# A change to a kernel

A Trainium2 kernel in Tile. Each change is traced through the code before it is run; then its result is given, and at the end why.

## The inputs

From the reference program:

~~~python
D_MODEL = 1024
BATCH = 1
SEQ = 1024
DEPTH = 1
DEC_BATCH = 1
DEC_SEQ = 32
PAST_LEN = 512
CHUNK = 64
N_META = 16
Q_BLOCK = 128
N_GROUPS = 4
GROUP_W = D_MODEL // N_GROUPS
HEAD_DIM = 64
N_HEADS = GROUP_W // HEAD_DIM
LRU_BLOCKS = 4
LRU_BW = GROUP_W // LRU_BLOCKS
LRU_C = 8.0
CONV_W = 4
D_FF = 2816
FFN_CONV = 3
ALPHA = (2.0 * DEPTH) ** 0.25
BETA_INIT = (8.0 * DEPTH) ** -0.25
LN_EPS = 1e-5
RMS_EPS = 1e-6
IN_SPLITS = (GROUP_W, GROUP_W,
             GROUP_W, GROUP_W, GROUP_W, N_HEADS,
             GROUP_W, GROUP_W, GROUP_W,
             GROUP_W, GROUP_W, GROUP_W, N_HEADS, N_HEADS, GROUP_W)
D_IN = 12 * GROUP_W + 3 * N_HEADS
STATE_NAMES = ('lru_conv', 'lru_h', 'fox_k', 'fox_v', 'fox_logf', 'sb_k', 'sb_v', 'dn_conv', 'dn_S', 'ffn_conv')
kernel_name = 'hybrid_streaming_encoder_step'
_first_inputs = setup_inputs
_narrow_inputs = setup_inputs
~~~

The reference program's inputs, by name, type and shape:

~~~text
x_prompt: float32 [1, 1024, 1024]
x_sample: float32 [1, 32, 1024]
state_lru_conv: float32 [1, 1, 3, 256]
state_lru_h: float32 [1, 1, 256]
cache_fox_k: float32 [1, 1, 512, 4, 64]
cache_fox_v: float32 [1, 1, 512, 4, 64]
cache_fox_logf: float32 [1, 1, 512, 4]
cache_sb_k: float32 [1, 1, 512, 4, 64]
cache_sb_v: float32 [1, 1, 512, 4, 64]
state_dn_conv: float32 [1, 1, 3, 768]
state_dn_S: float32 [1, 1, 4, 64, 64]
state_ffn_conv: float32 [1, 1, 2, 2816]
meta_tokens: float32 [16, 1024]
ln_in_g: float32 [1024]
ln_in_b: float32 [1024]
w_in: float32 [1, 1024, 3084]
b_in: float32 [1, 3084]
lru_conv_w: float32 [1, 4, 256]
lru_conv_b: float32 [1, 256]
lru_w_a: float32 [1, 4, 64, 64]
lru_b_a: float32 [1, 256]
lru_w_x: float32 [1, 4, 64, 64]
lru_b_x: float32 [1, 256]
lru_lambda: float32 [1, 256]
dn_conv_w: float32 [1, 4, 768]
dn_a_log: float32 [1, 4]
dn_dt_bias: float32 [1, 4]
dn_norm_g: float32 [1, 64]
grp_norm_g: float32 [1, 3, 256]
w_o: float32 [1, 1024, 1024]
ln1_g: float32 [1, 1024]
ln1_b: float32 [1, 1024]
ffn_w_in: float32 [1, 1024, 5632]
ffn_conv_w: float32 [1, 3, 2816]
ffn_conv_b: float32 [1, 2816]
ffn_w_out: float32 [1, 2816, 1024]
ln2_g: float32 [1, 1024]
ln2_b: float32 [1, 1024]
~~~

## The kernel

This version passes the check below. Parts that the changes do not touch are left out, as marked.

~~~python
# ... lines 1 to 5 stand in the diff
F32 = mybir.dt.float32
F32R = mybir.dt.float32r
I32 = mybir.dt.int32
AF = mybir.ActivationFunctionType
OP = mybir.AluOpType
AX = mybir.AxisListType
P = 128
D = 1024
NS = 32
NM = 16
SEQ = 1024
T = NS + NM + SEQ
# ... lines 18 to 22 left out
ALPHA = 2.0 ** 0.25
LN_EPS = 1e-5
RMS_EPS = 1e-6
NEG = -1e30
UW = 1080
TB = [(0, 48)] + [(48 + 128 * i, 128) for i in range(8)]
# ... lines 29 to 34 left out
def AP(t, offset, ap):
    return bass.AP(tensor=t.tensor, offset=t.offset + offset, ap=ap)
class Gen:
    def __init__(self, tc, ins, outs, ctx):
# ... lines 39 to 44 stand in the diff
        self.wp = tp("wp", 2)
        self.tp = tp("tp", 2)
        self.hp = tp("hp", 1)
        self.pp = tp("pp", 2, space=bass.MemoryType.PSUM)
        self.dp = tp("dp", 1, space=bass.MemoryType.DRAM)
    def nm(self, s):
        self.n += 1
        return f"{s}_{self.n}"
    def C(self, shape, name, dt=F32):
        return self.cp.tile(shape, dt, name=name, tag=name)
    def U(self, name="u", dt=F32, w=UW):
        t = self.up.tile([P, UW], dt, name=self.nm(name), tag="U")
        return t if w == UW else t[:, :w]
    def S(self, shape, tag, bufs=2, dt=F32):
        return self.tp.tile(shape, dt, name=self.nm(tag), tag=tag, bufs=bufs)
    def H(self, name, w=384, dt=F32):
        return self.hp.tile([P, 384], dt, name=self.nm(name), tag="h1", bufs=NH1)[:, :w]
    def S1(self, name, n=256):
        return self.tp.tile([P, 256], F32, name=self.nm(name), tag="s1", bufs=NS1)[:, :n]
    def PS(self, name="ps"):
        return self.pp.tile([P, 512], F32, name=self.nm(name), tag="ps", bufs=2)
# ... lines 66 to 72 stand in the diff
        r = self.nc.scalar.activation(out, in_, f, bias=bias, scale=scale, **k)
        if f in TABLES["all"]:
            assert f in TABLES[self.tab], (f, self.tab)
# ... lines 76 to 81 stand in the diff
                               reason="activation table")
    def table(self, name):
        ld = self.nc.scalar.preload_act_table_set(name).ins
# ... lines 85 to 87 left out
    def tt(self, out, a, b, op, eng=None):
        return (eng or self.nc.vector).tensor_tensor(out, a, b, op)
    def ts(self, out, a, s1, s2, op0, op1=None, eng=None):
        eng = eng or self.nc.vector
        if op1 is None:
            return eng.tensor_scalar(out, a, s1, None, op0)
        return eng.tensor_scalar(out, a, s1, s2, op0, op1)
    def stt(self, out, a, s, b, op0, op1, eng=None):
        return (eng or self.nc.vector).scalar_tensor_tensor(out, a, s, b, op0, op1)
    def mm(self, out, l, r, start, stop):
        return self.nc.tensor.matmul(out, l, r, start=start, stop=stop)
# ... lines 99 to 101 left out
    def rsqrt(self, out, v, tmp, eng=None):
        self.act(tmp, v, AF.Ln)
        self.act(out, tmp, AF.Exp, scale=-0.5)
# ... lines 105 to 113 left out
        for _ in range(3):
# ... lines 115 to 117 left out
    def consts(self):
        nc, I = self.nc, self.I
# ... lines 120 to 145 left out
        self.ones = self.C([P, P], "ones")
# ... lines 147 to 156 left out
        def pack(rows, parts, extra=0):
# ... lines 158 to 165 left out
        ps = self.PS()
# ... lines 167 to 174 left out
        ps = self.PS()
# ... lines 176 to 180 left out
        ps = self.PS()
# ... lines 182 to 207 left out
    def ln_in(self):
        nc, I = self.nc, self.I
        self.hT = [[self.U("hh", F32R, T) for _ in range(8)], [self.U("hl", F32R, T) for _ in range(8)]]
        for ci, (c0, cw) in enumerate(CH):
# ... lines 212 to 222 left out
            for f in range(8):
# ... lines 224 to 230 left out
                hi, lo = self.hT[0][f][:, c0:c0 + cw], self.hT[1][f][:, c0:c0 + cw]
                nc.vector.tensor_copy(hi, hs[:, :cw])
                self.tt(lo, hs[:, :cw], hi.bitcast(F32), OP.subtract, nc.gpsimd)
    def normalise(self, x, n):
        nc = self.nc
        st = self.S([P, 2, 6], "bst", 3)
# ... lines 237 to 243 left out
    def split_w(self, src, ap, n, m):
        nc = self.nc
        w = n * m
        st = self.wp.tile([P, 512], F32, name=self.nm("wst"), tag="wst", bufs=NWS)[:, :w]
        hi = self.wp.tile([P, 512], F32R, name=self.nm("whi"), tag="whi", bufs=NWH)[:, :w]
        lo = self.wp.tile([P, 512], F32R, name=self.nm("wlo"), tag="wlo", bufs=NWH)[:, :w]
        nc.sync.dma_start(st.rearrange("p (k m) -> p k m", k=n), ap)
        self.act(hi, st, AF.Copy)
        self.tt(lo, st, hi.bitcast(F32), OP.subtract, nc.gpsimd)
        return hi, lo
    def load_w(self, src, ld, row, nk, col):
        H, L = [], []
        for k0 in range(0, nk, 4):
            n = min(4, nk - k0)
            hi, lo = self.split_w(src, AP(src, (row + P * k0) * ld + col, [[ld, P], [P * ld, n], [1, P]]), n, P)
            for i in range(n):
# ... lines 260 to 269 stand in the diff
            self.mm(ps[:, :cw], whi[k], xh[k][:, c0:c0 + cw], k == 0, False)
            self.mm(ps[:, :cw], whi[k], xl[k][:, c0:c0 + cw], False, False)
            self.mm(ps[:, :cw], wlo[k], xh[k][:, c0:c0 + cw], False, k == n - 1)
    def proj(self, c, evac):
        whi, wlo = self.load_w(self.I["w_in"], 3084, 0, 8, c)
        for ci, (c0, cw) in enumerate(CH):
            ps = self.MM()
            self.dense_chunk(ps, whi, wlo, self.hT[0], self.hT[1], c0, cw)
            evac(ps, ci, c0, cw)
    def proj_t(self, key):
        nc, I, O = self.nc, self.I, self.O
# ... lines 281 to 297 stand in the diff
        self.vd[key] = dr
        nx = w - 256
        if nx:
            ex = self.ex[key] = self.C([P, 9, nx], "ex" + key)
            nc.vector.memset(ex, 0.0)
        bias = self.H("bias_v", w)
        o = 0
        for c, k in pieces:
            nc.sync.dma_start(bias[:, o:o + k], AP(I["b_in"], c, [[0, P], [1, k]]))
            o += k
        for tb, (t0, n) in enumerate(TB):
            ps = self.MM()
            for k in range(8):
                xh, xl = self.hT[0][k][:, t0:t0 + n], self.hT[1][k][:, t0:t0 + n]
                wh, wl = hi[k // 4][:, k % 4, :], lo[k // 4][:, k % 4, :]
# ... lines 313 to 334 left out
    def evac_pad(self, dst, pad, ps, ci, c0, cw, bias=None, f=AF.Identity):
# ... lines 336 to 343 left out
        ps = self.PS()
# ... lines 345 to 354 left out
        ps = self.PS()
# ... lines 356 to 370 left out
        self.act(e, z, AF.Exp, scale=-1.0)
# ... lines 372 to 400 left out
    def lru(self):
        nc = self.nc
        G3 = [(0, 359), (359, 358), (717, 358)]
        L = LP
        hs, st = [], []
# ... lines 406 to 443 left out
        for f in range(2):
# ... lines 445 to 447 left out
            self.proj(C_LRU_G + P * f, lambda ps, ci, c0, cw: self.act(g[:, c0:c0 + cw], ps[:, :cw], AF.Gelu_apprx_tanh,
                                                                     bias=b))
# ... lines 450 to 453 left out
        ps = self.PS()
        for tb, (t0, n) in enumerate(TB):
# ... lines 456 to 479 left out
        x, e, g, eg, el, hb, be, hb2 = (t[:, i] for i in range(8))
# ... lines 481 to 486 left out
        self.act(e, e, AF.Exp, scale=-1.0)
        self.act(e, e, AF.Ln, bias=1.0)
# ... lines 489 to 497 left out
        ps = self.PS()
# ... lines 499 to 510 left out
        ps = self.PS()
        self.mm(ps[:, 0:72], self.ones, gi, True, True)
        self.dn_G = self.C([P, 9, 2, 2], "dnG")
# ... lines 514 to 518 left out
    def dn_conv(self, idx):
        nc = self.nc
        L = LP
# ... lines 522 to 542 left out
    def cols(self, y, tb):
        if tb == 0:
            return [(y[:, 0:32], 0, 32), (y[:, 35:51], 32, 16)]
        t0 = TB[tb][0] + 3
        return [(y[:, t0:t0 + P], 0, P)]
    def dn_norms(self, ys):
        nc = self.nc
        ps = self.PS()
# ... lines 551 to 566 left out
        self.ts(r[:, :, 0, :], r[:, :, 0, :], 0.125, None, OP.mult)
        self.dn_ri = r
    def dn_begin(self):
        nc = self.nc
        h4 = lambda s: s.rearrange("p (h d) -> p h d", h=4)
        t0 = self.U("dn0", F32, 1024)
        w0 = t0[:, 512:704].rearrange("p (i t) -> p i t", i=4)
        self.KT, self.VB, self.qgT, self.MA = [h4(t0[:48, 0:256])], [h4(t0[:48, 256:512])], [w0[:, 0:2]], [None]
        self.wT0, self.xe0, self.A0 = w0[:, 2:4], h4(t0[:48, 704:896]), h4(t0[:64, 896:1024])
        self.M0 = self.U("dnM0", F32, 1024)[:64].rearrange("p (u t) -> p u t", u=32)
        nc.gpsimd.memset(self.M0, 0.0)
# ... lines 578 to 583 stand in the diff
            self.qgT += self.dn_blocks("qg", (2, P), 256)
        if tb % 2 == 1:
            self.MA += self.dn_blocks("dnMA", (4, 2, 64), 512)
        m, le = (self.m32, 32) if tb == 0 else (self.m64, 64)
        gm, dm = (self.S1(x, 4 * le).rearrange("p (h t) -> p h t", h=4) for x in ("gm", "dm"))
        leb = m[2][:, None, :].to_broadcast([P, 4, le])
        self.tt(gm, self.dn_g[:, tb, :, None].to_broadcast([P, 4, le]), leb, OP.mult, nc.gpsimd)
        ps = self.PS()
        self.mm(ps[:, :4 * le], m[1], gm, True, True)
        self.act(dm, ps[:, :4 * le].rearrange("p (h t) -> p h t", h=4), AF.Exp)
        self.tt(dm, dm, leb, OP.mult, nc.gpsimd)
        pa = self.PW()
# ... lines 596 to 607 left out
        kb, qh, qg = (w[:, i] for i in range(3))
# ... lines 609 to 614 left out
        pt = self.PW()
# ... lines 616 to 622 left out
        self.act(fT[:, 0:4, :n], v[:, 0, :, :n], AF.Copy)
        self.act(fT[:, 4:6, :n], v[:, 1, 0:2, :n], AF.Copy)
        self.act(self.qgT[tb][:, :, :n], v[:, 1, 2:4, :n], AF.Copy)
        pm = self.PW()
        for pr in range(2):
            for e in range(2):
                r = slice(64 * e, 64 * e + 64)
                for c0, cn in self.dn_chunks(tb):
                    o = pm[c0:c0 + cn, e, P * pr:P * pr + P].rearrange("p (m t) -> p m t", m=2)[:, :, :cn]
                    self.mm(o, fT[r, 4 + pr, c0:c0 + cn], fT[r, 2 * pr:2 * pr + 2, c0:c0 + cn], True, True)
        pv = pm.rearrange("p e (a m t) -> p e a m t", a=4, m=2)
        he = lambda a: a.rearrange("p (a e) t -> p e a t", e=2)
        for e in range(2):
# ... lines 636 to 641 stand in the diff
                for mi, dst in ((0, self.M0[q, 0:4]), (1, self.A0[q])):
                    self.tt(he(dst)[:, e, :, :cn], pv[q, e, 0:2, mi, :cn], he(dm)[q, e, :, :cn], OP.mult)
    def dn_substitute(self, mu, np_):
        nc = self.nc
        x = self.U("mx", F32, 1024)[:np_]
# ... lines 647 to 650 left out
        for j in range(31):
            a, b = 31 - j, j + 1
            tv = tmp[:, :a * b].rearrange("p (i c) -> p i c", i=a)
            self.tt(tv, mu[:, j + 1:, j:j + 1].to_broadcast([np_, a, b]),
# ... lines 655 to 657 left out
    def dn_wu(self, tb, e, r64):
# ... lines 659 to 662 left out
        kt, vb = self.KT[tb][:n], self.VB[tb][:n]
        self.tt(ke[:n], kt, bc(self.dn_be), OP.mult, nc.gpsimd)
        self.tt(kt, kt, bc(self.dn_el), OP.mult, nc.gpsimd)
        pu, pw = self.PS(), self.PW()
# ... lines 667 to 678 left out
        else:
            nc.vector.tensor_copy(self.wT[tb].rearrange("p a (c t) -> p c a t", c=2), wv[:, :, 0:2, :])
    def dn_solve0(self):
# ... lines 682 to 685 left out
        xt = self.U("xt", F32, 1024)[:64].rearrange("p (u t) -> p u t", u=32)
        nc.vector.transpose(xt.rearrange("p u t -> p t u"), x)
        e = self.xe0
        nc.gpsimd.memset(e, 0.0)
        for c0, cn in self.dn_chunks(0):
            r = slice(c0, c0 + cn)
            nc.gpsimd.tensor_copy(e[r, :, c0:c0 + cn], xt[r, 0:4, :cn])
# ... lines 693 to 703 stand in the diff
        xt = self.U("xt", F32, 1024).rearrange("p (u t) -> p u t", u=32)
        xn = self.U("xn", F32, 1024).rearrange("p (u t) -> p u t", u=32)
        nc.vector.transpose(xn.rearrange("p u s -> p s u"), x.rearrange("p t s -> p s t"))
        nc.vector.transpose(xt.rearrange("p u t -> p t u"), x)
        self.wT = [self.wT0]
        for i in range(2):
            self.wT += self.dn_blocks("wt", (2, P), 256)
            us = slice(16 * i, 16 * i + 16)
            xe = self.U("xe", F32, 1024).rearrange("p (u t) -> p u t", u=16)
            for g in range(4):
# ... lines 714 to 720 stand in the diff
                ra, rb = slice(64 * c, 64 * c + 32), slice(64 * c + 32, 64 * c + 64)
                for u in range(16):
                    tb, h = 1 + 4 * i + u // 4, u % 4
                    self.mm(py[rb, 32 * u:32 * u + 32], self.MA[tb][ra, h, 0, 32:64], xn[ra, 16 * i + u, :], True, True)
                self.act(y[rb], py[rb], AF.Copy, scale=-1.0)
            for c in range(2):
                ra, rb = slice(64 * c, 64 * c + 32), slice(64 * c + 32, 64 * c + 64)
                for u in range(16):
                    self.mm(px[ra, 32 * u:32 * u + 32], y[rb, 32 * u:32 * u + 32], xt[rb, 16 * i + u, :], True, True)
                nc.vector.tensor_copy(xe[ra, :, 32:64], px[ra].rearrange("p (u t) -> p u t", u=16))
            for b in range(4):
                self.dn_wu(1 + 4 * i + b, lambda r, h: xe[r, 4 * b + h, :], [slice(0, 64), slice(64, 128)])
    def dn_chain(self):
        nc, I = self.nc, self.I
# ... lines 735 to 737 left out
        half = [slice(0, 64), slice(64, 128)]
        S = ring[2]
        for e in range(2):
            nc.sync.dma_start(S[half[e], :, e, :], AP(I["state_dn_S"], 4096 * e, [[64, 64], [8192, 2], [1, 64]]))
        pa, pb = self.PW(), self.PW()
        ws, pos = pa[:, 0], [pa[:, 1], pb[:, 0]]
        pS = ws[:, 256:384].rearrange("p (a d) -> p a d", a=2)
        step = 0
        for tb, (t0, n) in enumerate(TB):
            po = pos[tb % 2]
            for ic, (c0, cn) in enumerate(self.dn_chunks(tb)):
                r = slice(c0, c0 + cn)
                if tb == 0 and ic == 1:
# ... lines 751 to 775 stand in the diff
                    for e in range(2):
                        h = 2 * pr + e
                        a = self.A0[r, h, :cn] if tb == 0 else self.MA[tb][r, h, 1, :]
                        self.mm(po[r, 64 * h:64 * h + 64], a, vb[r, h, :], S is None, S is None or e == 1)
                S = Sn
            self.dn_out(tb, po)
        self.dn_store(S, "p_dn_S")
    def dn_out(self, tb, po):
        nc = self.nc
        t0, n = TB[tb]
# ... lines 786 to 788 left out
        on = self.S1("on")[:n]
# ... lines 790 to 797 left out
        pt = self.PS()
        for pr in range(2):
# ... lines 800 to 807 left out
    def qk_proj(self, key):
        nc, O = self.nc, self.O
        cq, ck = (C_FQ, C_FK) if key == "f" else (C_SQ, C_SK)
        oname = "fox_k" if key == "f" else "sb_k"
        small = self.qS[key] = self.C([P, 2, 2, 32], "smq" + key)
        for pr in range(2):
            for isk in range(2):
                dr = self.dp.tile([2, P, T], F32R, name=f"scr{key}{pr}{isk}", tag=f"scr{key}{pr}{isk}")
                self.qk[key, pr, isk] = dr
                c = (ck if isk else cq) + P * pr
                o8 = (0 if key == "f" else 2) + pr
                bias = self.bin[c] if isk else self.bin8[:, o8:o8 + 1]
                def ev(ps, ci, c0, cw):
                    x = self.H("qx", 384)
                    hi = self.H("qhi", 384, F32R)
                    lo = self.H("qlo", 384, F32R)
                    self.act(x[:, :cw], ps[:, :cw], AF.Identity, bias=bias, scale=1.0 if isk else 0.125)
                    nc.vector.tensor_copy(hi[:, :cw], x[:, :cw])
                    self.tt(lo[:, :cw], x[:, :cw], hi[:, :cw].bitcast(F32), OP.subtract, nc.gpsimd)
                    for i, t in ((0, hi), (1, lo)):
                        nc.sync.dma_start(dr[i, :, c0:c0 + cw].bitcast(F32), t[:, :cw].bitcast(F32))
                    if ci == 0:
                        self.ts(small[:, isk, pr, :], x[:, 0:32], 1.0, None, OP.mult, eng=nc.gpsimd)
                    if not isk:
                        return
                    po = self.PS()
                    ks = self.H("ks", 384).rearrange("p (b d) -> p b d", b=3)
                    o = 0
                    tbs = CHTB[ci]
                    for i, tb in enumerate(tbs):
                        n = TB[tb][1]
                        self.tr(po[:n, P * i:P * i + P], x[:, o:o + n])
                        o += n
                    i0 = 0
                    if ci == 0:
                        nc.scalar.copy(ks[:48, 0, :], po[:48, 0:P])
                        i0 = 1
                        nc.scalar.dma_start(AP(O["s_" + oname], P * pr, [[256, NS], [1, P]]), ks[:NS, 0, :])
                        nc.scalar.dma_start(AP(O["p_" + oname], P * pr, [[256, NM], [1, P]]), ks[NS:48, 0, :])
                    nc.scalar.copy(ks[:, i0:, :], po[:, P * i0:3 * P].rearrange("p (b d) -> p b d", d=P))
                    r0 = NM + P * (tbs[i0] - 1)
                    nc.scalar.dma_start(AP(O["p_" + oname], r0 * 256 + P * pr, [[256, P], [P * 256, 3 - i0], [1, P]]),
                                        ks[:, i0:, :])
                self.proj(c, ev)
    def fox_logf(self):
        nc, I, O = self.nc, self.I, self.O
# ... lines 854 to 858 left out
        self.act(e, e, AF.Exp, scale=-1.0)
        self.act(e, e, AF.Ln, bias=1.0)
# ... lines 861 to 869 left out
        nf = self.U("nf")
# ... lines 871 to 883 left out
        self.nfd = self.dp.tile([4, T], F32, name="nfd", tag="nfd")
# ... lines 885 to 906 left out
        for key, op in (("f", OP.is_gt), ("s", OP.is_ge)):
# ... lines 908 to 910 left out
    def load_v(self, key):
# ... lines 912 to 914 left out
        vs, vm = (v0[:r, 260 * i:260 * i + 260].rearrange("p (h d) -> p h d", h=4)[:, :, :vw] for i, r in ((0, 32), (1, 16)))
        vt = [self.U("v" + key, F32, 4 * 4 * vw).rearrange("p (b h d) -> p b h d", b=4, h=4) for _ in range(2)]
# ... lines 917 to 926 left out
    def stacked(self, key, h):
        nc = self.nc
        pr, h2 = divmod(h, 2)
        r = slice(64 * h2, 64 * h2 + 64)
        q = self.U("qst", F32R, T)
        kh = self.U("kst", F32R, T)
        kl = self.U("klt", F32R, T)
        dq, dk = self.qk[key, pr, 0], self.qk[key, pr, 1]
        b = lambda a: a.bitcast(F32)
        for half in range(2):
            o = slice(64 * half, 64 * half + 64)
            nc.sync.dma_start(b(q[o, 32:T]), b(dq[half, r, 32:T]))
            nc.sync.dma_start(b(kh[o, 32:T]), b(dk[0, r, 32:T]))
            nc.sync.dma_start(b(kl[o, 32:T]), b(dk[1, r, 32:T]))
        return q, kh, kl
    def attn_chunks(self, j):
        runs = [(0, j)] if j < 8 else [(0, 1), (2, 8)]
        return [(a, b, 32 if a == 0 else 48 + P * (a - 1), 48 + P * b) for a, b in runs]
    def scores(self, st, key, j, b, k0, k1):
        q, kh, kl = st
        z = self.PW().rearrange("p b c -> p (b c)")
        q0, n = (32, 16) if j == 0 else (TB[j][0], P)
        w = k1 - k0
        m = self.mneg_r if key == "f" else self.mnegs_r
        for s in range(0, w, 512):
            e = min(s + 512, w)
            d0, d1 = max(s, q0 - k0), min(e, q0 - k0 + n)
            diag = b == j and d0 < d1
            self.mm(z[:n, s:e], q[:, q0:q0 + n], kh[:, k0 + s:k0 + e], True, False)
            self.mm(z[:n, s:e], q[:, q0:q0 + n], kl[:, k0 + s:k0 + e], False, not diag)
            if diag:
                self.mm(z[:n, d0:d1], self.identr[:n, :n], m[:n, d0 - (q0 - k0):d1 - (q0 - k0)], False, True)
        return z[:n, :w], n
    def attn_row(self, key, h, j, blocks, n, V, ot):
        nc = self.nc
        vw = 65 if key == "f" else 64
        vs, vm, vt, _ = V
        x = self.PS()
        o = x[32:48, 256:256 + vw] if j == 0 else x[:, 256:256 + vw]
# ... lines 966 to 976 stand in the diff
            if key == "f":
# ... lines 978 to 986 stand in the diff
            rc = rc[32:48] if j == 0 else rc
            nc.vector.reciprocal(rc, o[:, 64:65])
            self.ts(dst, o[:, 0:64], rc, None, OP.mult)
        else:
            nc.vector.tensor_copy(dst, o)
    def attn(self, key):
        nc = self.nc
        V = self.load_v(key)
# ... lines 995 to 1009 stand in the diff
        for kb in range(a, b + 1):
            w = 16 if kb == 0 else P
# ... lines 1012 to 1050 stand in the diff
        vw = 65 if key == "f" else 64
        kc = self.U("kc", F32, 1024).rearrange("p (b d) -> p b d", b=4)
        nc.scalar.dma_start(kc, I[kn].rearrange("a b (n p) h d -> p (a b n) (h d)", p=P))
# ... lines 1054 to 1056 left out
        for b in range(4):
            nc.scalar.dma_start(vc[:, b, :, 0:64], I[vn].rearrange("a b (n p) h d -> (a b n) p h d", p=P)[b])
        kT = self.U("kTp", F32, 1024).rearrange("p (a k) -> p a k", a=2)
        for pr in range(2):
            ps = self.PS()
# ... lines 1062 to 1064 left out
        z = self.PW().rearrange("p b c -> p (b c)")
        sm = self.qS[key]
        for h in range(4):
            pr, h2 = divmod(h, 2)
            r = slice(64 * h2, 64 * h2 + 64)
            o = slice(32 * h, 32 * h + 32)
# ... lines 1071 to 1073 left out
            self.mm(z[:, 0:512], self.selh, self.nfs[:, 0:512], False, True)
            self.mm(z[:, 512:544], self.selh, self.nfs[:, 512:544], False, False)
        self.mm(z[:, 512:544], self.ident, self.msk[key], False, True)
# ... lines 1077 to 1087 stand in the diff
        pt = self.U("pt", F32, 512).rearrange("p (b n) -> p b n", b=4)
        nc.scalar.copy(pt, ps.rearrange("p (b n) -> p b n", b=4))
        x = self.PS()
        self.tr(x[:32, :P], p[:, 512:544])
        pn = self.S([32, P], "pn", 1)
        nc.vector.tensor_copy(pn, x[:32, :P])
        po = self.PS()
        for h in range(4):
            o = po[0:32, vw * h:vw * h + vw]
            for b in range(4):
                self.mm(o, pt[:, b, 32 * h:32 * h + 32], vc[:, b, h, :], b == 0, False)
            self.mm(o, pn[:, 32 * h:32 * h + 32], vs[:, h, :], False, True)
        src = po[0:32, 0:4 * vw].rearrange("p (h d) -> p h d", h=4)
# ... lines 1101 to 1107 left out
    def attn_out(self, key, ot):
# ... lines 1109 to 1112 left out
        for tb, (t0, n) in enumerate(TB):
            self.act(sq[:n], ot[tb][:n], AF.Square, accum_out=v[:n, tb:tb + 1])
        self.rms_done(v, r)
        for tbs in ([0], [1, 2, 3, 4], [5, 6, 7, 8]):
            t0 = TB[tbs[0]][0]
# ... lines 1118 to 1126 left out
    def residual(self):
        self.h = [self.U("h", F32, D) for _ in range(9)]
        for tb, (t0, n) in enumerate(TB):
            for half in range(2):
                ps = self.PS()
                for i in range(4):
                    for j in range(2):
                        self.mm(ps[:n, P * i:P * i + P], self.hT[j][4 * half + i][:, t0:t0 + n], self.identr, j == 0, j == 1)
                self.act(self.h[tb][:n, 512 * half:512 * half + 512], ps[:n], AF.Copy, scale=ALPHA)
    def w_o(self, k0, i):
        nc = self.nc
        xh, xl = [], []
        for k in (k0, k0 + 1):
            x = self.U("cat", F32, T)
            nc.sync.dma_start(x, self.catd[k])
            hi, lo = self.U("ch", F32R, T), self.U("cl", F32R, T)
            self.act(hi, x, AF.Copy)
            self.tt(lo, x, hi.bitcast(F32), OP.subtract, nc.gpsimd)
# ... lines 1145 to 1151 stand in the diff
                    a, b = xh[k][:, t0:t0 + n], xl[k][:, t0:t0 + n]
                    self.mm(ps[:n], a, wh[k], k == 0, False)
                    self.mm(ps[:n], b, wh[k], False, False)
                    self.mm(ps[:n], a, wl[k], False, k == 1)
                h = self.h[tb][:n, 512 * half:512 * half + 512]
                if i is None:
                    self.tt(h, h, ps[:n], OP.add)
                else:
                    self.stt(h, ps[:n], self.rms_r[i][:n, tb:tb + 1], h, OP.mult, OP.add)
# ... lines 1161 to 1171 left out
    def ln1(self):
# ... lines 1173 to 1175 left out
        for ci, (c0, cw) in enumerate(CH):
            for tb in CHTB[ci]:
                self.layer_norm(self.h[tb], TB[tb][1], gains)
            for f in range(8):
# ... lines 1180 to 1185 left out
                hi, lo = self.x1[0][f][:, c0:c0 + cw], self.x1[1][f][:, c0:c0 + cw]
                self.act(hi, ps[:, :cw], AF.Copy)
                self.tt(lo, ps[:, :cw], hi.bitcast(F32), OP.subtract)
    def ffn_tile(self, f):
        nc, I = self.nc, self.I
        L = 1074
# ... lines 1192 to 1194 left out
        whi, wlo = self.load_w(I["ffn_w_in"], 2 * DFF, 0, 8, P * f)
        for ci, (c0, cw) in enumerate(CH):
# ... lines 1197 to 1208 left out
        whi, wlo = self.load_w(I["ffn_w_in"], 2 * DFF, 0, 8, DFF + P * f)
        hi, lo = self.U("ah", F32R, T), self.U("al", F32R, T)
        for ci, (c0, cw) in enumerate(CH):
            ps = self.MM()
            self.dense_chunk(ps, whi, wlo, self.x1[0], self.x1[1], c0, cw)
            a = y[:, c0:c0 + cw]
            if ci == 0:
                self.tt(a[:, 0:NS], g[:, 0:NS], ps[:, 0:NS], OP.mult)
                self.tt(a[:, NS:cw], g[:, NS + 2:cw + 2], ps[:, NS:cw], OP.mult)
            else:
                self.tt(a, g[:, c0 + 2:c0 + cw + 2], ps[:, :cw], OP.mult)
# ... lines 1220 to 1266 stand in the diff
                self.tr(ps[:48, P * i:P * i + P], self.acc0[:, 48 * (4 * half + i):48 * (4 * half + i) + 48])
            h = self.h[0][:48, 512 * half:512 * half + 512]
# ... lines 1269 to 1276 stand in the diff
        f = 0
        for g, n in enumerate(FFN_GROUPS):
            acts = []
            f0 = f
            for i in range(n):
                acts.append(self.ffn_tile(f))
                f += 1
            if f < NFT:
                self.ffn_out(f0, acts, g == 0)
            else:
                self.ffn_last(f0, acts)
    def ln2(self, tb, gains):
# ... lines 1289 to 1291 left out
        if tb == 0:
            nc.sync.dma_start(AP(O["y_sample"], 0, [[D, NS], [1, D]]), y[:NS])
        else:
            nc.sync.dma_start(AP(O["y_prompt"], (tb - 1) * P * D, [[D, P], [1, D]]), y)
    def build(self):
        self.catd = self.dp.tile([8, P, T], F32, name="catd", tag="catd")
# ... lines 1298 to 1300 left out
        self.consts()
        self.lru_params()
        self.table(T_GELU)
# ... lines 1304 to 1312 stand in the diff
        self.dn_norms(ys)
        self.dn_begin()
        for tb in range(9):
            self.dn_pre(tb, ys)
            if tb == 0:
                self.dn_solve0()
# ... lines 1319 to 1334 stand in the diff
NU, NH1, NS1, NWS, NWH = 35, 6, 6, 3, 4
LP = 1075
FFN_GROUPS = [4, 4, 4, 4, 4, 2]
TABLES = {"natural_log_exp_and_others": (AF.Exp, AF.Ln), "gelu_apprx_tanh_and_others": (AF.Tanh, AF.Gelu_apprx_tanh),
          "sqrt_and_others": (AF.Sqrt,), "all": (AF.Exp, AF.Ln, AF.Tanh, AF.Gelu_apprx_tanh, AF.Sqrt)}
T_EXP, T_GELU, T_SQRT = "natural_log_exp_and_others", "gelu_apprx_tanh_and_others", "sqrt_and_others"
_INS = ['x_prompt', 'x_sample', 'state_lru_conv', 'state_lru_h', 'cache_fox_k', 'cache_fox_v', 'cache_fox_logf',
        'cache_sb_k', 'cache_sb_v', 'state_dn_conv', 'state_dn_S', 'state_ffn_conv', 'meta_tokens', 'ln_in_g', 'ln_in_b',
        'w_in', 'b_in', 'lru_conv_w', 'lru_conv_b', 'lru_w_a', 'lru_b_a', 'lru_w_x', 'lru_b_x', 'lru_lambda', 'dn_conv_w',
        'dn_a_log', 'dn_dt_bias', 'dn_norm_g', 'grp_norm_g', 'w_o', 'ln1_g', 'ln1_b', 'ffn_w_in', 'ffn_conv_w',
        'ffn_conv_b', 'ffn_w_out', 'ln2_g', 'ln2_b']
def _state(pre, L):
# ... lines 1347 to 1368 left out
~~~

## The check

Each version is built for the chip and then run in the instruction-level simulator with its race detector on. The run must end, and the outputs must be finite and agree with the reference within bounds. A version can fail by a data race, a semaphore race, a deadlock, NaN or inf, wrong values, a read of memory that it has not written, or a refusal by the build. The simulator fills memory that was never written with NaN and refuses most reads of bytes that still belong to an earlier tile. Tile gives a tile its slot at its first write; tiles of one tag take their slots in the order in which the code first writes them, while other ready work may be reordered; a deadlock over slots is found when the kernel is built. The race detector takes semaphore waits and drains, with what follows from them, as order. Queue order serves between TensorE's matmuls and transposes, except in the row-tile case below; on another engine it does not order a compute instruction's write after an earlier compute instruction's read, whatever the distance. It also counts as data races, when nothing orders them, two engines on one PSUM bank and 32-partition quadrant, reads included; two matmuls from different row tiles of one tiling mode into one bank and quadrant; and two Pool instructions in which different Q7 cores both read or both write the same 16 partitions, the cores being counted from each operand's start partition. A wait on an engine's compute instruction covers its earlier compute instructions. Most reads of SBUF or PSUM bytes last written under another tensor's name are refused, padding included.

## Change 1, to the kernel above

~~~diff
--- before.py
+++ after.py
@@ -1,5 +1,5 @@
 import math
-from contextlib import ExitStack
+from contextlib import ExitStack, contextmanager
 import concourse.bass as bass
 import concourse.tile as tile
 from concourse import mybir
@@ -39,6 +39,7 @@
         self.tc, self.nc, self.I, self.O, self.ctx = tc, tc.nc, ins, outs, ctx
         self.n = 0
         self.tab_users = []
+        self.mmi, self.wide = 0, True
         tp = lambda name, bufs, **k: ctx.enter_context(tc.tile_pool(name=name, bufs=bufs, **k))
         self.cp = tp("cp", 1)
         self.up = tp("up", NU)
@@ -66,7 +67,13 @@
     def PW(self, name="pw"):
         return self.pp.tile([P, 2, 512], F32, name=self.nm(name), tag="pw", bufs=2)
     def MM(self, name="mm"):
-        return self.pp.tile([P, 512], F32, name=self.nm(name), tag="mm", bufs=2)
+        i = self.mmi = (self.mmi + 1) % 6
+        if not self.wide or i < 2:
+            self.mmi %= 2
+            return self.pp.tile([P, 512], F32, name=self.nm(name), tag="mm", bufs=2)
+        if i % 2 == 0:
+            self.mmp = self.PW()
+        return self.mmp[:, i % 2]
     def act(self, out, in_, f, bias=0.0, scale=1.0, **k):
         if f == AF.Copy:
             return self.nc.scalar.activation(out, in_, f, scale=scale, **k)
@@ -76,6 +83,12 @@
             self.order(r.ins, self.tab_load)
             self.tab_users.append(r.ins)
         return r
+    @contextmanager
+    def first(self):
+        p = self.tc.cur_priority
+        self.tc.cur_priority = p - 100000
+        yield
+        self.tc.cur_priority = p + (self.tc.cur_priority - (p - 100000))
     def order(self, later, earlier):
         self.tc.add_manual_dep(later, earlier.name,
                                mybir.DependencyInfo(mybir.DependencyClass.NoSync, mybir.DependencyReason.DATA),
@@ -260,10 +273,16 @@
                 H.append(hi[:, P * i:P * i + P])
                 L.append(lo[:, P * i:P * i + P])
         return H, L
-    def load_rows(self, src, row, nk, half):
-        r = [self.split_w(src, AP(src, (row + P * k) * D + 512 * half, [[D, P], [P * D, 1], [1, 512]]), 1, 512)
-             for k in range(nk)]
-        return [a for a, _ in r], [b for _, b in r]
+    def load_rows(self, src, row, nk, c0, w):
+        H, L = [], []
+        g = 512 // w
+        for k0 in range(0, nk, g):
+            n = min(g, nk - k0)
+            hi, lo = self.split_w(src, AP(src, (row + P * k0) * D + c0, [[D, P], [P * D, n], [1, w]]), n, w)
+            for i in range(n):
+                H.append(hi[:, w * i:w * i + w])
+                L.append(lo[:, w * i:w * i + w])
+        return H, L
     def dense_chunk(self, ps, whi, wlo, xh, xl, c0, cw):
         n = len(xh)
         for k in range(n):
@@ -281,17 +300,21 @@
         pieces = {"s": ((C_SV, 256), (C_DAB, 8)), "f": ((C_FV, 260),), "g": ((C_DG, 256),)}[key]
         w = sum(x[1] for x in pieces)
         hi, lo = [], []
+        g = 512 // w
         for half in range(2):
-            st = self.U("wvs", F32, 4 * w).rearrange("p (k m) -> p k m", k=4)
-            o = 0
-            for c, k in pieces:
-                nc.sync.dma_start(st[:, :, o:o + k], AP(I["w_in"], half * 512 * 3084 + c,
-                                                       [[3084, P], [P * 3084, 4], [1, k]]))
-                o += k
             h = self.U("wvh", F32R, 4 * w).rearrange("p (k m) -> p k m", k=4)
             l = self.U("wvl", F32R, 4 * w).rearrange("p (k m) -> p k m", k=4)
-            self.act(h, st, AF.Copy)
-            self.tt(l, st, h.bitcast(F32), OP.subtract, nc.gpsimd)
+            for k0 in range(0, 4, g):
+                st = self.wp.tile([P, 512], F32, name=self.nm("wst"), tag="wst", bufs=NWS)[:, :g * w]
+                st = st.rearrange("p (k m) -> p k m", k=g)
+                o = 0
+                for c, k in pieces:
+                    nc.sync.dma_start(st[:, :, o:o + k], AP(I["w_in"], (half * 512 + k0 * P) * 3084 + c,
+                                                           [[3084, P], [P * 3084, g], [1, k]]))
+                    o += k
+                hk, lk = h[:, k0:k0 + g, :], l[:, k0:k0 + g, :]
+                self.act(hk, st, AF.Copy)
+                self.tt(lk, st, hk.bitcast(F32), OP.subtract, nc.gpsimd)
             hi.append(h)
             lo.append(l)
         dr = self.dp.tile([9, P, 256], F32, name="vd" + key, tag="vd" + key)
@@ -578,6 +601,8 @@
     def dn_pre(self, tb, ys):
         nc = self.nc
         n = TB[tb][1]
+        if tb == 1:
+            self.md = self.U("md", F32, 1024).rearrange("p (u t) -> p u t", u=32)
         if tb % 4 == 1:
             self.KT += self.dn_blocks("kt", (4, 64), 256)
             self.VB += self.dn_blocks("vb", (4, 64), 256)
@@ -636,6 +661,11 @@
             if tb:
                 o = self.MA[tb].rearrange("p (a e) m t -> p e a m t", e=2)[:, e]
                 self.tt(o, pv[:, e, 0:2], he(dm)[:, e, :, None, :].to_broadcast([P, 2, 2, 64]), OP.mult)
+                if e:
+                    for g in range(4):
+                        r, c = slice(32 * g, 32 * g + 32), 32 * (g % 2)
+                        self.ts(self.md[r, 4 * tb - 4:4 * tb], self.MA[tb][r, :, 0, c:c + 32], 1.0, None, OP.mult,
+                                eng=nc.gpsimd)
                 continue
             for c0, cn in self.dn_chunks(0):
                 q = slice(c0, c0 + cn)
@@ -693,11 +723,7 @@
         self.dn_wu(0, lambda r, h: e[r, h, :], [slice(0, 48)])
     def dn_solve(self):
         nc = self.nc
-        md = self.U("md", F32, 1024).rearrange("p (u t) -> p u t", u=32)
-        for tb in range(1, 9):
-            for g in range(4):
-                r, c = slice(32 * g, 32 * g + 32), 32 * (g % 2)
-                self.ts(md[r, 4 * tb - 4:4 * tb], self.MA[tb][r, :, 0, c:c + 32], 1.0, None, OP.mult, eng=nc.gpsimd)
+        md = self.md
         mu = self.U("mu", F32, 1024).rearrange("p (t s) -> p t s", t=32)
         nc.vector.transpose(mu, md.rearrange("p u t -> p t u"))
         x = self.dn_substitute(mu, P)
@@ -714,7 +740,7 @@
                 r, c = slice(32 * g, 32 * g + 32), 32 * (g % 2)
                 if g % 2:
                     nc.gpsimd.memset(xe[r, :, 0:32], 0.0)
-                self.ts(xe[r, :, c:c + 32], xt[r, us, :], 1.0, None, OP.mult, eng=nc.gpsimd)
+                self.act(xe[r, :, c:c + 32], xt[r, us, :], AF.Copy)
             py, px = self.PS(), self.PS()
             y = self.U("dny", F32, 512)
             for c in range(2):
@@ -751,25 +777,26 @@
                     self.dn_store(S, "s_dn_S")
                     S = None
                 vb = self.VB[tb]
-                if S is not None:
-                    sg = self.S([P, 2, 64], "dnSg", 2)
-                    for e in range(2):
-                        self.tt(sg[half[e]], S[half[e], :, e, :],
-                                self.dn_G[half[e], tb, ic, :, None].to_broadcast([64, 2, 64]), OP.mult, nc.gpsimd)
-                    for pr in range(2):
-                        self.mm(ws[r, P * pr:P * pr + P], self.wT[tb][:, pr, r], S[:, pr], True, True)
-                    vv = vb[r].rearrange("p h d -> p (h d)")
-                    self.tt(vv, vv, ws[r, 0:256], OP.subtract)
-                for h in range(4):
-                    pr, e = divmod(h, 2)
-                    self.mm(pS[half[e], pr, :], self.KT[tb][r, h, :], vb[r, h, :], True, True)
                 Sn = ring[step % 3]
                 step += 1
-                for e in range(2):
+                with self.first():
                     if S is not None:
-                        self.tt(Sn[half[e], :, e, :], pS[half[e]], sg[half[e]], OP.add)
-                    else:
-                        nc.vector.tensor_copy(Sn[half[e], :, e, :], pS[half[e]])
+                        sg = self.S([P, 2, 64], "dnSg", 2)
+                        for e in range(2):
+                            self.tt(sg[half[e]], S[half[e], :, e, :],
+                                    self.dn_G[half[e], tb, ic, :, None].to_broadcast([64, 2, 64]), OP.mult, nc.gpsimd)
+                        for pr in range(2):
+                            self.mm(ws[r, P * pr:P * pr + P], self.wT[tb][:, pr, r], S[:, pr], True, True)
+                        vv = vb[r].rearrange("p h d -> p (h d)")
+                        self.tt(vv, vv, ws[r, 0:256], OP.subtract)
+                    for h in range(4):
+                        pr, e = divmod(h, 2)
+                        self.mm(pS[half[e], pr, :], self.KT[tb][r, h, :], vb[r, h, :], True, True)
+                    for e in range(2):
+                        if S is not None:
+                            self.tt(Sn[half[e], :, e, :], pS[half[e]], sg[half[e]], OP.add)
+                        else:
+                            nc.vector.tensor_copy(Sn[half[e], :, e, :], pS[half[e]])
                 for pr in range(2):
                     if S is not None:
                         self.mm(po[r, P * pr:P * pr + P], self.qgT[tb][:, pr, r], S[:, pr], True, False)
@@ -966,11 +993,10 @@
         self.tr(x[:16, 0:n], blocks[0])
         t0 = self.S([16, P], "pt0", 2)
         nc.vector.tensor_copy(t0[:, :n], x[:16, :n])
-        self.mm(o, t0[:, :n], vm[:, h, :], True, j == 0)
         pt = self.U("pt", F32, 1024).rearrange("p (b n) -> p b n", b=8) if j else None
         for a in range(1, j + 1, 4):
             g = min(4, j + 1 - a)
-            ps = self.PS()
+            ps = self.MM()
             for i in range(g):
                 self.tr(ps[:, P * i:P * i + P], blocks[a + i])
             dst, src = pt[:, a - 1:a - 1 + g, :], ps[:, :P * g].rearrange("p (g n) -> p g n", n=P)
@@ -978,9 +1004,9 @@
                 self.act(dst, src, AF.Copy)
             else:
                 nc.vector.tensor_copy(dst, src)
-            for i in range(g):
-                kb = a + i
-                self.mm(o, pt[:, kb - 1, :], vt[(kb - 1) // 4][:, (kb - 1) % 4, h, :], False, kb == j)
+        self.mm(o, t0[:, :n], vm[:, h, :], True, j == 0)
+        for kb in range(1, j + 1):
+            self.mm(o, pt[:, kb - 1, :], vt[(kb - 1) // 4][:, (kb - 1) % 4, h, :], False, kb == j)
         dst = ot[j][32:48 if j == 0 else P, 64 * h:64 * h + 64] if j == 0 else ot[j][:, 64 * h:64 * h + 64]
         if key == "f":
             rc = self.S([P, 1], "rc", 2)
@@ -995,15 +1021,28 @@
         ot = [V[3]] + [u[:, b] for u in (self.U("ot", F32, 1024).rearrange("p (b d) -> p b d", b=4) for _ in range(2))
                      for b in range(4)]
         self.sample_attn(key, V[0], ot[0])
-        for h in range(4):
-            st = self.stacked(key, h)
-            nf = None
-            if key == "f":
-                nf = self.U("nfb", F32, T)
-                nc.scalar.dma_start(nf[:, 32:T], AP(self.nfd, h * T + 32, [[0, P], [1, T - 32]]))
-            for j in range(9):
-                blocks, n = self.fox_row(st, nf, j) if key == "f" else self.sb_row(st, j)
-                self.attn_row(key, h, j, blocks, n, V, ot)
+        rows = [(h, j) for h in range(4) for j in range(9)]
+        stages = self.fox_stages if key == "f" else self.sb_stages
+        live = {}
+        for t in range(len(rows) + len(stages)):
+            for s in range(len(stages) + 1):
+                if not 0 <= t - s < len(rows):
+                    continue
+                h, j = rows[t - s]
+                if s == 0 and j == 0:
+                    st = self.stacked(key, h)
+                    nf = None
+                    if key == "f":
+                        nf = self.U("nfb", F32, T)
+                        nc.scalar.dma_start(nf[:, 32:T], AP(self.nfd, h * T + 32, [[0, P], [1, T - 32]]))
+                if s < len(stages):
+                    d = live.setdefault(t - s, {})
+                    if s == 0:
+                        d.update(st=st, nf=nf, j=j, n=16 if j == 0 else P)
+                    stages[s](d)
+                else:
+                    d = live.pop(t - s)
+                    self.attn_row(key, h, j, d["blocks"], d["n"], V, ot)
         self.attn_out(key, ot)
     def row_blocks(self, a, b, p):
         out, o = {}, 0
@@ -1012,39 +1051,51 @@
             out[kb] = p[:, o:o + w]
             o += w
         return out
-    def fox_row(self, st, nf, j):
-        nc = self.nc
-        s = self.U("s", F32, T)
-        mx = self.S([P, 3], "mx", 3)
+    @property
+    def fox_stages(self):
+        return [self.fox_max, self.fox_exp]
+    @property
+    def sb_stages(self):
+        return [self.sb_log, self.sb_sum]
+    def fox_max(self, d):
+        nc, n, j = self.nc, d["n"], d["j"]
+        s = d["s"] = self.U("s", F32, T)
+        mx = d["mx"] = self.S([P, 3], "mx", 4)
         ch = self.attn_chunks(j)
         for i, (a, b, k0, k1) in enumerate(ch):
-            z, n = self.scores(st, "f", j, b, k0, k1)
-            nc.vector.tensor_tensor_reduce(s[:n, k0 - 32:k1 - 32], z, nf[:n, k0:k1], 1.0, 2 * NEG, OP.add, OP.max,
+            z, n = self.scores(d["st"], "f", j, b, k0, k1)
+            nc.vector.tensor_tensor_reduce(s[:n, k0 - 32:k1 - 32], z, d["nf"][:n, k0:k1], 1.0, 2 * NEG, OP.add, OP.max,
                                            mx[:n, i:i + 1])
         nc.vector.tensor_reduce(mx[:n, 2:3], mx[:n, 0:len(ch)], AX.X, OP.max, negate=True)
-        p = s[:n, 0:k1 - 32]
-        self.act(p, p, AF.Exp, bias=mx[:n, 2:3])
-        return self.row_blocks(0, j, p), n
-    def sb_chunk(self, z, n, w, carry):
-        nc = self.nc
+    def fox_exp(self, d):
+        n, j = d["n"], d["j"]
+        p = d["s"][:n, 0:16 + P * j]
+        self.act(p, p, AF.Exp, bias=d["mx"][:n, 2:3])
+        d["blocks"] = self.row_blocks(0, j, p)
+    def softplus_log(self, z, n, w):
         e = self.U("sbe", F32, w)[:n]
-        c = self.U("sbc", F32, w)[:n]
         self.act(e, z, AF.Abs)
         self.act(e, e, AF.Exp, scale=-1.0)
         self.act(e, e, AF.Ln, bias=1.0)
+        return e
+    def sb_probs(self, z, e, n, w, carry):
+        c = self.U("sbc", F32, w)[:n]
         self.stt(e, z, 0.0, e, OP.max, OP.add)
-        nc.vector.tensor_tensor_scan(c[:, ::-1], self.ones[:n, 0:1].to_broadcast([n, w]), e[:, ::-1], carry,
-                                     OP.mult, OP.add)
+        self.nc.vector.tensor_tensor_scan(c[:, ::-1], self.ones[:n, 0:1].to_broadcast([n, w]), e[:, ::-1], carry,
+                                          OP.mult, OP.add)
         self.tt(e, z, c, OP.subtract)
         self.act(e, e, AF.Exp)
-        return e, c[:, 0:1]
-    def sb_row(self, st, j):
-        carry, blocks = 0.0, {}
-        for a, b, k0, k1 in reversed(self.attn_chunks(j)):
-            z, n = self.scores(st, "s", j, b, k0, k1)
-            p, carry = self.sb_chunk(z, n, k1 - k0, carry)
-            blocks.update(self.row_blocks(a, b, p))
-        return blocks, n
+        return c[:, 0:1]
+    def sb_log(self, d):
+        d["z"] = []
+        for a, b, k0, k1 in reversed(self.attn_chunks(d["j"])):
+            z, n = self.scores(d["st"], "s", d["j"], b, k0, k1)
+            d["z"].append((z, self.softplus_log(z, n, k1 - k0), k1 - k0, a, b))
+    def sb_sum(self, d):
+        carry, d["blocks"] = 0.0, {}
+        for z, e, w, a, b in d["z"]:
+            carry = self.sb_probs(z, e, d["n"], w, carry)
+            d["blocks"].update(self.row_blocks(a, b, e))
     def sample_attn(self, key, vs, o0):
         nc, I = self.nc, self.I
         kn, vn = ("cache_fox_k", "cache_fox_v") if key == "f" else ("cache_sb_k", "cache_sb_v")
@@ -1077,11 +1128,12 @@
         z = z[:, 0:544]
         if key == "f":
             p = self.U("psm", F32, 544)
-            mx = self.S([P, 3], "mx", 3)
+            mx = self.S([P, 3], "mx", 4)
             nc.vector.tensor_reduce(mx[:, 0:1], z, AX.X, OP.max, negate=True)
             self.act(p, z, AF.Exp, bias=mx[:, 0:1])
         else:
-            p, _ = self.sb_chunk(z, P, 544, 0.0)
+            p = self.softplus_log(z, P, 544)
+            self.sb_probs(z, p, P, 544, 0.0)
         ps = self.PS()
         for b in range(4):
             self.tr(ps[:, P * b:P * b + P], p[:, P * b:P * b + P])
@@ -1145,7 +1197,7 @@
             xh.append(hi)
             xl.append(lo)
         for half in range(2):
-            wh, wl = self.load_rows(self.I["w_o"], P * k0, 2, half)
+            wh, wl = self.load_rows(self.I["w_o"], P * k0, 2, 512 * half, 512)
             for tb, (t0, n) in enumerate(TB):
                 ps = self.MM()
                 for k in range(2):
@@ -1220,47 +1272,48 @@
             self.act(hi[:, c0:c0 + cw], a, AF.Copy)
             self.tt(lo[:, c0:c0 + cw], a, hi[:, c0:c0 + cw].bitcast(F32), OP.subtract, nc.gpsimd)
         return hi, lo
-    def ffn_acc(self, tb, half, wh, wl, acts, first):
+    def ffn_acc(self, tb, c0, wh, wl, acts, first):
         t0, n = TB[tb]
         m = len(acts)
-        ps = self.MM()
+        ps = self.MM()[:n, :256]
         for k, (xh, xl) in enumerate(acts):
             a, b = xh[:, t0:t0 + n], xl[:, t0:t0 + n]
-            self.mm(ps[:n], a, wh[k], k == 0, False)
-            self.mm(ps[:n], b, wh[k], False, False)
-            self.mm(ps[:n], a, wl[k], False, k == m - 1)
-        h = self.h[tb][:n, 512 * half:512 * half + 512]
+            self.mm(ps, a, wh[k], k == 0, False)
+            self.mm(ps, b, wh[k], False, False)
+            self.mm(ps, a, wl[k], False, k == m - 1)
+        h = self.h[tb][:n, c0:c0 + 256]
         if first:
-            self.stt(h, h, ALPHA, ps[:n], OP.mult, OP.add)
+            self.stt(h, h, ALPHA, ps, OP.mult, OP.add)
         else:
-            self.tt(h, h, ps[:n], OP.add)
-    def ffn_acc0(self, half, wh, wl, acts, first):
+            self.tt(h, h, ps, OP.add)
+    def ffn_acc0(self, c0, wh, wl, acts, first):
         m = len(acts)
         ps = self.MM()
-        for i in range(4):
+        for i in range(2):
             o = ps[:, 48 * i:48 * i + 48]
             c = slice(P * i, P * i + P)
             for k, (xh, xl) in enumerate(acts):
                 self.mm(o, wh[k][:, c], xh[:, 0:48], k == 0, False)
                 self.mm(o, wh[k][:, c], xl[:, 0:48], False, False)
                 self.mm(o, wl[k][:, c], xh[:, 0:48], False, k == m - 1)
-        a = self.acc0[:, 192 * half:192 * half + 192]
+        a = self.acc0[:, 3 * c0 // 8:3 * c0 // 8 + 96]
         if first:
-            self.nc.vector.tensor_copy(a, ps[:, :192])
+            self.nc.vector.tensor_copy(a, ps[:, :96])
         else:
-            self.tt(a, a, ps[:, :192], OP.add)
+            self.tt(a, a, ps[:, :96], OP.add)
     def ffn_out(self, f0, acts, first):
-        for half in range(2):
-            wh, wl = self.load_rows(self.I["ffn_w_out"], P * f0, len(acts), half)
-            self.ffn_acc0(half, wh, wl, acts, first)
+        for c0 in range(0, D, 256):
+            wh, wl = self.load_rows(self.I["ffn_w_out"], P * f0, len(acts), c0, 256)
+            self.ffn_acc0(c0, wh, wl, acts, first)
             for tb in range(1, 9):
-                self.ffn_acc(tb, half, wh, wl, acts, first)
+                self.ffn_acc(tb, c0, wh, wl, acts, first)
     def ffn_last(self, f0, acts):
-        w = [self.load_rows(self.I["ffn_w_out"], P * f0, len(acts), half) for half in range(2)]
+        quarters = range(0, D, 256)
+        w = [self.load_rows(self.I["ffn_w_out"], P * f0, len(acts), c0, 256) for c0 in quarters]
         self.store_states2()
         gains = self.gain_tiles("ln2")
-        for half in range(2):
-            self.ffn_acc0(half, *w[half], acts, False)
+        for c0 in quarters:
+            self.ffn_acc0(c0, *w[c0 // 256], acts, False)
         for half in range(2):
             ps = self.PS()
             for i in range(4):
@@ -1269,8 +1322,8 @@
             self.stt(h, h, ALPHA, ps[:48], OP.mult, OP.add)
         self.ln2(0, gains)
         for tb in range(1, 9):
-            for half in range(2):
-                self.ffn_acc(tb, half, *w[half], acts, False)
+            for c0 in quarters:
+                self.ffn_acc(tb, c0, *w[c0 // 256], acts, False)
             self.ln2(tb, gains)
     def ffn(self):
         self.acc0 = self.H("acc0")
@@ -1304,9 +1357,11 @@
         self.ln_in()
         self.lru()
         self.proj_t("g")
+        self.proj_t("s")
+        self.proj_t("f")
         ys = [[self.dn_conv(2 * i + pr) for pr in range(2)] for i in range(3)]
         self.store_states1()
-        self.proj_t("s")
+        self.wide = False
         self.table(T_EXP)
         self.attn_consts()
         self.dn_gates()
@@ -1319,16 +1374,16 @@
         self.dn_solve()
         self.dn_chain()
         self.qk_proj("s")
+        self.qk_proj("f")
+        self.fox_logf()
+        self.residual()
         self.attn("s")
-        self.proj_t("f")
-        self.fox_logf()
-        self.qk_proj("f")
-        self.residual()
-        self.attn("f")
         self.w_o(0, 0)
         self.w_o(6, None)
+        self.attn("f")
         self.w_o(4, 2)
         self.w_o(2, 1)
+        self.wide = True
         self.ln1()
         self.table(T_GELU)
         self.ffn()
~~~

### Trace

1. Hunks in order.
 - Import of `contextmanager`; `mmi`, `wide` added.
 - `MM()` may hand out halves of tag "pw" tiles.
 - `first()` shifts priority.
 - `load_rows` takes column start and width (tags wst, whi, wlo).
 - `proj_t` stages through "wst" instead of tag "U".
 - `md` is made and filled in `dn_pre`.
 - `xe` copies move from Pool to ScalarE.
 - The `dn_chain` state update sits under `first()`.
 - `attn_row` transposes through `MM()` and defers its matmuls.
 - `attn` becomes a three-deep row pipeline (tags U, pw, ps, mm, mx).
 - Row functions are split into stages.
 - FFN output goes by 256 columns.
 - `build` is reordered.

2. `MM()` in wide mode. `mmi` starts at 0; calls give i = 1, 2, 3, 4, 5, 0. i = 1 and 0 use "mm"; i = 2 and 4 make a pw tile, 3 and 5 take its second half. Could a half be requested with no `mmp`? With wide off, `self.mmi %= 2` leaves 0 or 1, so the next wide i is 1 or 2, and 2 makes the tile. Each half is 512 fp32, one whole 2 KiB bank, so the halves do not collide. Banks: ps 2, mm 2, pw 2 x 2 = 8, the whole of PSUM. No growth.

3. `load_rows`. With w = 256, g = 2, `split_w` gets n = 2, m = 256, so 512 columns. A four-tile group needs two whi slots; `ffn_last` has two activations, so each quarter needs one tile, four in all, against `NWH` = 4. They fit exactly. With w = 512, g = 1 and the call in `w_o` is the earlier one.

4. `ffn_acc0`. For c0 = 256 the slice is 96:192; the reader uses `48 * (4 * half + i)`, tile 2 at 96. c0 = 768 gives 288:384, the end of a 384-wide tile. The groups for i = 0 and 1 run one after the other in one bank, so a later start clears only bits of a finished group. Indices agree.

5. `proj_t`. w = 264 and 260 give g = 1, w = 256 gives g = 2. `k0` runs 0..3 or 0, 2, and `h[:, k0:k0+g, :]` covers all four tiles before `hi[k // 4][:, k % 4, :]` reads them. The source offset `(half * 512 + k0 * P) * 3084 + c` matches. The moved calls read `hT`, which `ln_in` has written.

6. `md`. Are both head parities of `MA[tb]` written before the copy? The copy stands under `if e:`, after the e = 1 write, and e = 0 was an earlier trip. Columns 4*tb-4..4*tb for tb = 1..8 fill 0..32. One U slot is held through the loop: hT 16, ys 6, dn0 1, KT/VB/qg/MA 2+2+2+4, md 1, making 34 of 35. Any temporaries in the left-out lines are not counted; the total cannot be formed.

7. `xe`: ScalarE reads and writes SBUF at quadrant starts, and the Pool memset touches other columns (0:32 of odd quadrants, against c = 32). Legal.

8. `dn_chain`. Could hoisting break the state ring? `Sn` is `ring[step % 3]`; a write at step k+3 waits for the readers of that buffer because the dependencies come from the traced accesses, and priority only picks among ready work. `ws`, `pS` share a bank apart from `po`, and each step's `pS` depends through `vb`, `ws` and `S` on the previous step's reads. Closed by that data chain.

9. `attn_row`. `x` is a ps tile; its transpose is read into `t0`, then `o` accumulates in one unbroken group starting at `t0`. `pt` blocks are all written before the kb loop. The transposes use tag mm, with nothing else held there. Closed.

10. Fox pipeline. `fox_max` reads z into `s` and drops it within the stage. At j = 8 there are two chunks, the first z being free after its reduce; nothing later in code is needed to free it. `mx` with 4 slots covers the rows live at once.

11. Stick-breaking pipeline. `sb_log` stores z in `d["z"]`; the last reader is `self.tt(e, z, c, OP.subtract)` in `sb_probs`, called by `sb_sum` one trip later. So a pw tile is held across trips. First trips: t = 0 takes z(row 0). At t = 1, s = 0 takes z(row 1), then s = 1 runs `sb_sum` of row 0 and frees its slot. Two slots suffice while each row has one chunk.

12. The trip t = 8. `attn_chunks(8)` returns `[(0, 1), (2, 8)]`, two chunks, each calling `scores`, hence two `PW()` tiles. When the trip begins z(row 7) is held, since `sb_sum` of row 7 is s = 1 of this same trip, after s = 0. Row 8's first z (896 wide) takes the second slot. The second z (144 wide) needs a third, and "pw" has `bufs=2`. It must await the release of z(row 7).

13. Can `sb_sum` of row 7 run ahead of the blocked chunk? Its instructions are independent of row 8's data, so they might be reordered. But `sb_probs` first writes `c = self.U("sbc", ...)`, a tag U tile. In code order the U first writes are: e of row 8 chunk one, e of row 8 chunk two (`self.act(e, z, AF.Abs)`), then c of row 7. First writes of one tag keep code order, so c(row 7) must follow e(row 8, chunk two), even with free U slots.

14. The cycle: z2(row 8) waits for z(row 7) to be released; that needs the subtract with c(row 7); c(row 7) waits behind e2(row 8); e2(row 8) reads z2(row 8). The replaced code ran `sb_chunk` directly after `scores`, so each z was released before a third was needed. No alternative path frees z(row 7), because both `stt` and `tt` read it and the latter needs c.

15. `build` order: `residual` now precedes attention, `qk_proj("f")` and `fox_logf` precede it too, so hT's readers finish before. The `w_o` calls for groups 4 and 2 follow both `attn` calls. No read moves before its writer.

16. Weighing: steps 2 to 5, 7 to 10 and 15 show no fault, and the U total of step 6 stays open. The cycle of step 14 follows from the chunk counts and two pw slots, independent of timing, and would be found at build before anything runs. The forecast is a deadlock over slots in `attn("s")`, at the first row with j = 8.

Verdict before the run: it deadlocks (chance of passing: 7 in 100).

### Result

The version deadlocked.

~~~text
DeadlockException: Deadlock detected!
Tile whi_1070_7029 (needed by I-7032, InstActivation from kernel.py::79) is waiting for a slot of tag 'whi' of pool 'wp' (bufs=4); all of that tag's slots are held by whi_1034_6849, whi_1037_6855, whi_1049_6933, whi_1052_6939.
Tile wst_1087_7118 (needed by I-7121, InstDMACopy from kernel.py::263) is waiting for a slot of tag 'wst' of pool 'wp' (bufs=3); all of that tag's slots are held by wst_1069_7028, wst_1072_7034, wst_1084_7112.
Tile pw_780_5751 (needed by I-5752, InstMatmult from kernel.py::111) is waiting for a slot of tag 'pw' of pool 'pp' (bufs=2); all of that tag's slots are held by pw_770_5705, pw_778_5741.
If the tiles on a line above must be live at the same time, raise bufs= for their tag or give some of them another tag.
  line 1419, in kernel: with tile.TileContext(nc) as tc:
~~~

## Trying a fix

Steps 12 to 14 found it: `pw_770` is z of row 7, `pw_778` and `pw_780` are row 8's two chunks. The `whi` and `wst` lines are likely weights for `w_o`, queued behind. Row 8's 144-column chunk needs a slot outside "pw"; one "mm" bank holds it.

~~~diff
--- before.py
+++ after.py
@@ -972,5 +972,5 @@
     def scores(self, st, key, j, b, k0, k1):
         q, kh, kl = st
-        z = self.PW().rearrange("p b c -> p (b c)")
+        z = self.MM() if key == "s" and b < j else self.PW().rearrange("p b c -> p (b c)")
         q0, n = (32, 16) if j == 0 else (TB[j][0], P)
         w = k1 - k0
~~~

`b < j` holds only for row 8's chunk (0, 1). Then "pw" carries one z per row, so two slots serve trips 8 and 9 alike, and the stage order stays. The held "mm" slot leaves one for row 6's transposes, each copied out before the next; PSUM stays at eight banks. A race or a shortage of U slots that the deadlock hid could still show, so passing is likely, not sure. Chance of passing: 77 in 100.

The patched version passed the check.

The run confirms that moving row 8's 144-column z to "mm" closes the slot cycle, with no race and no shortage of U slots in the check; the patched version was not run on a chip. The patch cures the fault and keeps the stage order. While that z is held, row 6's two transpose groups share the one remaining "mm" slot. `fox_max` needs no such change, since it drops z within its stage.

## Why change 1 failed

The rule, stated with the check, is that tiles of one tag are first written in the order in which the code writes them. A free U slot therefore did not help: row 7's `sbc` had to come after row 8's second `sbe`, which could not be written before its scores had a slot.

On a chip. The build stops while the instructions are being ordered, so no program exists and nothing reaches a chip.

The trace in hindsight. Steps 12 to 14 decided it, and by the right cause. Step 8 overstates: in the chunk that begins with `S = None`, `pS` depends on neither `ws` nor `S`, so its data chain is broken there, and the traced accesses to `pS` itself keep the write after the previous read. Step 6's tag U tally rests on the left-out `dn_blocks`; the step itself left the total open. The message names whi, wst and pw, not U, so that sum is not what stopped this build. Step 9's remark that nothing else is held in tag mm fits the failing version; in the patched version row 8's narrow z is held there across a trip. The patch leaves the code of steps 2 to 8 and the order in step 15 alone, and the patched version passes, which speaks for the outcome of those steps as far as the check goes.

To carry over. When a loop is turned into a software pipeline whose stages hold a tile across trips, count the tiles of that tag that must be live at once on the fullest trip, those held from the trip before included. If they exceed the tag's slots, check whether the freeing stage waits for the blocked one, by data or because it first writes a tile of a tag that the blocked stage must write earlier.
